# A change to a kernel

A Trainium2 kernel in raw Bass for eight cores. Each change is traced through the code before it is run; then its result is given, and at the end why.

## The inputs

From the reference program:

~~~python
D_MODEL = 1024
BATCH = 8
SEQ = 4096
DEPTH = 2
N_EVEN = (DEPTH + 1) // 2
N_ODD = DEPTH // 2
D_A = D_MODEL // 2
CONV_WIDTH = 31
CONV_PAD = CONV_WIDTH // 2
N_POOL = 4
POOL_WINDOWS = (2, 4, 8, 16)
D_B = D_MODEL // 2
G_POOL = D_B // N_POOL
N_FOURIER = 4
D_C = D_MODEL // 2
H_C = D_C // N_FOURIER
N_SGU = 4
D_D = D_MODEL // 2
H_D = D_D // N_SGU
CHUNK = 128
D_IN_EVEN = 2 * D_A + D_B
D_IN_ODD = D_C + 2 * D_D
D_MIX = D_A + D_B
D_FF = ((8 * D_MODEL // 3 + 255) // 256) * 256
EPS = 1e-6
kernel_name = "hybrid_conv_pool_fourier_sgu_encoder"
def setup_inputs(seed: int = 0) -> dict:
    key = jax.random.key(seed)
    ks = jax.random.split(key, 24)
    f32 = jnp.float32
    nrm = lambda k, shape, scale: jax.random.normal(k, shape, f32) * scale
    return {
        'x': jax.random.normal(ks[0], (BATCH, SEQ, D_MODEL), f32),
        'mix_norm_g': 1.0 + nrm(ks[1], (DEPTH, D_MODEL), 0.02),
        'ffn_norm_g': 1.0 + nrm(ks[2], (DEPTH, D_MODEL), 0.02),
        'ev_w_in': nrm(ks[3], (N_EVEN, D_MODEL, D_IN_EVEN), D_MODEL ** -0.5),
        'ev_conv_w': nrm(ks[4], (N_EVEN, CONV_WIDTH, D_A), CONV_WIDTH ** -0.5),
        'ev_conv_b': nrm(ks[5], (N_EVEN, D_A), 0.02),
        'ev_ln_g': 1.0 + nrm(ks[6], (N_EVEN, D_A), 0.02),
        'ev_ln_b': nrm(ks[7], (N_EVEN, D_A), 0.02),
        'ev_pool_w': nrm(ks[8], (N_EVEN, N_POOL, G_POOL, G_POOL), G_POOL ** -0.5),
        'ev_pool_scale': 1.0 + nrm(ks[9], (N_EVEN, N_POOL, G_POOL), 0.02),
        'ev_w_out': nrm(ks[10], (N_EVEN, D_MIX, D_MODEL), D_MIX ** -0.5),
        'od_w_in': nrm(ks[11], (N_ODD, D_MODEL, D_IN_ODD), D_MODEL ** -0.5),
        'od_fourier_w': nrm(ks[12], (N_ODD, N_FOURIER, H_C, H_C), H_C ** -0.5),
        'od_v_ln_g': 1.0 + nrm(ks[13], (N_ODD, N_SGU, H_D), 0.02),
        'od_v_ln_b': nrm(ks[14], (N_ODD, N_SGU, H_D), 0.02),
        'od_spatial_w': nrm(ks[15], (N_ODD, N_SGU, CHUNK, CHUNK), CHUNK ** -0.5),
        'od_spatial_b': 1.0 + nrm(ks[16], (N_ODD, N_SGU, CHUNK), 0.02),
        'od_w_out': nrm(ks[17], (N_ODD, D_MIX, D_MODEL), D_MIX ** -0.5),
        'ffn_w_gate': nrm(ks[18], (DEPTH, D_MODEL, D_FF), D_MODEL ** -0.5),
        'ffn_w_up': nrm(ks[19], (DEPTH, D_MODEL, D_FF), D_MODEL ** -0.5),
        'ffn_w_down': nrm(ks[20], (DEPTH, D_FF, D_MODEL), D_FF ** -0.5),
        'final_norm_g': 1.0 + nrm(ks[21], (D_MODEL,), 0.02),
    }
~~~

## The kernel

This version passes the check below. Parts that the changes do not touch are left out, as marked.

~~~python
import numpy as np
from contextlib import ExitStack
import concourse.bass as bass
import concourse.mybir as mybir
from concourse.bass_utils import run_bass_kernel_spmd
F32 = mybir.dt.float32
BF16 = mybir.dt.bfloat16
AF = mybir.ActivationFunctionType
ALU = mybir.AluOpType
S = 4096
D = 1024
DFF = 2816
NT = S // 128
NJ = DFF // 128
EPS = 1e-6
NSLOT = 4
class Eng:
    def __init__(self, es, nc, eng, name):
        self.e = eng
# ... lines 20 to 23 left out
    def wait(self, sem, val):
        k = id(sem)
        if self.seen.get(k, 0) >= val:
            return
        self.e.wait_ge(sem, val)
        self.seen[k] = val
# ... lines 30 to 43 left out
class K:
# ... lines 45 to 63 left out
    def take(self, key, lo, hi):
# ... lines 65 to 71 left out
        self.spans.append((lo, hi, d))
        return d
    def buf(self, name, off, shape, dt, n=None):
        sz = 2 if dt == BF16 else 4
        fs = int(np.prod(shape)) * sz
        self.uid += 1
        assert self.base + off + fs * (n or 1) <= self.end, name
        full = [128] + ([n] if n else []) + list(shape)
        t = self.nc.alloc_sbuf_tensor_at("%s_%d" % (name, self.uid), full, dt, offset=self.base + off,
                                          align_bytes=16)
        deps = []
        old = list(self.spans)
        for i in range(n or 1):
            lo, hi = off + i * fs, off + (i + 1) * fs
            d = Dep()
            d.key = (name, i)
            for (l, h, o) in old:
                if l < hi and lo < h:
                    o.dead = True
                    for ev in list(o.w.values()) + list(o.r.values()):
                        put(d.r, ev)
            self.spans.append((lo, hi, d))
            deps.append(d)
        return t, (deps if n else deps[0])
    def lazy(self, name, off, shape, dt, n, parts=None):
        fs = int(np.prod(shape)) * (2 if dt == BF16 else 4)
        self.uid += 1
        t = self.nc.alloc_sbuf_tensor_at("%s_%d" % (name, self.uid), [128, n] + list(shape), dt,
                                         offset=self.base + off, align_bytes=16)
        return t, Lazy(self, name, off, fs, parts)
    def split(self, d, n):
        out = []
        lo, hi = [(l, h) for (l, h, o) in self.spans if o is d][0]
        for i in range(n):
# ... lines 106 to 108 left out
            self.spans.append((lo, hi, x))
            out.append(x)
        return out
    def _pre(self, eng, reads, writes, addw=()):
        assert not any(d.dead for d in list(reads) + list(writes) + list(addw)), "bytes given away"
        for d in reads:
            for ev in d.w.values():
                eng.wait(*ev)
        for d in writes:
            for ev in list(d.w.values()) + list(d.r.values()):
                eng.wait(*ev)
        for d in addw:
            for ev in d.r.values():
                eng.wait(*ev)
    def _post(self, ev, reads, writes, addw=()):
# ... lines 124 to 130 left out
    def op(self, eng, fn, reads=(), writes=(), addw=()):
        self._pre(eng, reads, writes, addw)
        ev = eng.sig(fn(eng.e))
        self._post(ev, reads, writes, addw)
        return ev
    def mm(self, mms, reads=(), writes=(), addw=()):
# ... lines 137 to 139 left out
        for m in mms:
            o, l, r, st, sp = m[:5]
# ... lines 142 to 144 left out
            ins = self.nc.tensor.matmul(o, lhsT=l, rhs=r, start=st, stop=sp)
# ... lines 146 to 182 left out
KB = 1024
# ... lines 184 to 186 left out
def make_consts():
# ... lines 188 to 197 left out
    c["ident"] = np.eye(128, dtype=np.float32)
# ... lines 199 to 216 left out
IN_SHAPES = {
    "x": [NT, 128, D],
    "norm_g": [5, 128, D],
    "ev_w_in": [3, 8, 128, 512], "od_w_in": [3, 8, 128, 512],
    "ev_w_out": [8, 2, 128, 512], "od_w_out": [8, 2, 128, 512],
    "ffn_wgu": [2, NJ, 4, 128, 512],
    "ffn_wd": [2, NJ, 2, 128, 512],
# ... lines 224 to 232 left out
    "ident": [128, 128],
# ... lines 234 to 244 left out
def build():
    nc = bass.Bass("TRN2", target_bir_lowering=False)
    T = {n: nc.dram_tensor(n, s, F32, kind="ExternalInput").ap() for n, s in IN_SHAPES.items()}
    out = nc.dram_tensor("out", [NT, 128, D], F32, kind="ExternalOutput").ap()
    xres = nc.dram_tensor("xres", [NT, 128, D], F32, kind="Internal").ap()
    xr1 = nc.dram_tensor("xr1", [NT, 128, D], F32, kind="Internal").ap()
    xnat = nc.dram_tensor("xnat", [NT, 128, D], F32, kind="Internal").ap()
    hdr = nc.dram_tensor("hdr", [NT, 128, D], BF16, kind="Internal").ap()
    by_phase = lambda a: a.rearrange("(f t) (q p) d -> f p (t q) d", f=2, p=16)
    cdr = nc.dram_tensor("cdr", [S, 512], BF16, kind="Internal").ap()
    with ExitStack() as es:
# ... lines 256 to 267 left out
        k.op(pool, lambda e: e.memset(epsd[:], float(D * EPS)), writes=[d_epsd])
# ... lines 269 to 278 left out
        def load_gbc(idx, off, psum):
            t, d = k.buf("gbc", off, [D], F32)
            k.dma(sp, [(t[:], T["norm_g"][idx])], writes=[d])
# ... lines 282 to 285 left out
            return (o, wr), lambda: k.op(dve, lambda e: e.tensor_scalar(
                out=o, in0=t[:], scalar1=float(np.sqrt(D)), scalar2=None, op0=ALU.mult), reads=[d], writes=wr)
# ... lines 288 to 303 left out
        class Norm:
            def __init__(self, gbc, hb):
                self.gbc, self.d_gbc = gbc or (None, None)
                self.hb = hb
                self.st = {}
            def stat(self, t, ap, dep):
                s = rr("ss", 8)
                h, d_h = self.hb.next()
                self.st[t] = [s, ap, dep, h, d_h]
# ... lines 313 to 315 left out
            def scale(self, t):
                s, ap, dep, h, d_h = self.st[t]
# ... lines 318 to 320 left out
            def tr(self, t):
                h, d_h = self.st[t][3:]
                k.dma(sp, [(BIG[:, t, :, :], h)], reads=[d_h], writes=dB[t], transpose=True)
            def tr_pe(self, t, ident, d_ident, eng=1):
                h, d_h = self.st[t][3:]
                b = k.banks(2)
                pv = ps[:, b:b + 2, :].rearrange("p b (k q) -> p (b k) q", q=128)
                k.mm([(pv[:, kk, :], h[:, kk * 128:(kk + 1) * 128], ident[:], True, True) for kk in range(8)],
                     reads=[d_h, d_ident], writes=[psd[b], psd[b + 1]])
                evac(eng, BIG[:, t, :, :], pv, [psd[b], psd[b + 1]], dB[t])
            def store(self, t):
                h, d_h = self.st[t][3:]
                k.dma(sp, [(by_phase(hdr)[t // 16, t % 16], h)], reads=[d_h], addw=[d_hdr[t // 16]], own=d_h)
        def dma_runs(q, o, i, **kw):
            return k.dma(q, [(o.rearrange("p (b n) -> p b n", n=512), i.rearrange("b p n -> p b n"))], **kw)
        def h_tr(t):
            k.dma(sp, [(BIG[:, t, :, :], hdr[t])], reads=[d_hdr[t // 16]], writes=dB[t], transpose=True)
        def evac(which, o, i, reads, writes=(), addw=()):
# ... lines 339 to 342 left out
        def load_w_in(name, off):
            w, d = k.buf("w_in", off, [8, 512], BF16, 3)
            for i in range(3):
                k.dma(pool, [(w[:, i, :, :], T[name][i].rearrange("k p n -> p k n"))], writes=[d[i]])
            return w, d
        def load_w_out(name, off, after=()):
            w, d = k.buf("w_out", off, [D], BF16, 8)
            for i in (4, 6, 0, 2):
                dma_runs(pool, w[:, i:i + 2, :].rearrange("p k n -> p (k n)"),
                         T[name][i:i + 2].rearrange("k b p n -> (k b) p n"), reads=list(after), writes=d[i:i + 2])
            return w, d
        class Weights:
# ... lines 355 to 358 left out
            def fetch(self, upto):
                while self.n < min(upto, 4 * NJ):
                    s = self.n % NSLOT
                    dma_runs(pool, self.w[:, s].rearrange("p a b c -> p (a b c)"), T["ffn_wgu"][self.l, self.n % NJ],
                             writes=[self.d[s]])
                    self.n += 1
        class OutProj:
            def __init__(self, nrm, wo, d_wo, src, src_dep, dst, dst_dep, xr):
                self.nrm, self.wo, self.d_wo = nrm, wo, d_wo
                self.src, self.src_dep, self.dst, self.dst_dep = src, src_dep, dst, dst_dep
                self.xr = xr
                self.st = {}
            def load(self, t):
                x, d = self.xr.next()
                self.st[t] = [x, d, None]
                k.dma(sp, [(x, self.src(t))], reads=[self.src_dep[t]] if self.src_dep else [], writes=[d])
            def mm(self, t, part=None):
                if self.st[t][2] is None:
                    self.st[t][2] = k.banks(2)
                b = self.st[t][2]
# ... lines 379 to 381 left out
                for nh in range(2):
                    k.mm([(ps[:, b + nh, :], BIG[:, t, kk, :], self.wo[:, kk, nh * 512:(nh + 1) * 512], kk == 4, kk == 3,
                           [self.d_wo[kk]]) for kk in sel],
                         reads=[dB[t][0 if h else 1] for h in hs],
                         **({"addw": [psd[b + nh]]} if part == 1 else {"writes": [psd[b + nh]]}))
            def add(self, t):
                x, d, b = self.st[t]
# ... lines 389 to 391 left out
                self.nrm.stat(t, x, d)
        def ffn(l, W, op, nrm, gfin, xr, src, src_dep, bg=None, pre_down3=None, bgd=None, wdt=None, wd_at=None, pro=None, mid=None):
            last = nrm is None
            wd, d_wd = wdt or k.lazy("wd", 108 * KB, [D], BF16, NJ)
            gT, d_gT2 = k.lazy("gT", 64 * KB, [1024], BF16, NJ, 2)
            tmp, d_tmp = k.buf("tmp", 204 * KB, [512], F32)
            for c in range(4):
                st = {}
                def up(j, tg):
                    s = (c * NJ + j) % NSLOT
                    t0 = c * 8 + tg * 4
                    bl = []
                    for gu in range(2):
                        b = k.banks(1)
                        bl.append(b)
# ... lines 407 to 414 left out
                def s_load(i):
                    t = c * 8 + i
                    x, d = xr.next()
                    st[i] = [x, d, None]
# ... lines 419 to 421 left out
                def s_mm(i):
                    if st[i][2] is None:
                        st[i][2] = k.banks(2)
                    b = st[i][2]
                    if last and c * 8 + i == NT - 1:
                        for c0, c1, bb in last_cols(b):
                            k.mm([(ps[:, bb, 0:c1 - c0], gT[:, j, i * 128:(i + 1) * 128], wd[:, j, c0:c1],
                                   j == 0, j == NJ - 1, [d_gT2[j][i // 4], d_wd[j]]) for j in range(NJ)],
                                 writes=[psd[bb]])
                        return
                    if c == 0 and not last and i < 2:
                        if i == 1:
                            return
                        st[1][2] = k.banks(2)
                        for js in (range(6, NJ), range(6)):
                            for ii in range(2):
                                for nh in range(2):
                                    bb = st[ii][2] + nh
                                    k.mm([(ps[:, bb, :], gT[:, j, ii * 128:(ii + 1) * 128],
                                           wd[:, j, nh * 512:(nh + 1) * 512], j == 6, j == 5,
# ... lines 442 to 444 left out
                    for nh in range(2):
                        k.mm([(ps[:, b + nh, :], gT[:, j, i * 128:(i + 1) * 128], wd[:, j, nh * 512:(nh + 1) * 512],
                               j == 0, j == NJ - 1, [d_gT2[j][i // 4], d_wd[j]]) for j in range(NJ)],
                             writes=[psd[b + nh]])
                def s_add(i):
                    t = c * 8 + i
                    x, d, b = st[i]
# ... lines 452 to 455 left out
                    if not last:
                        k.dma(sp, [(by_phase(xnat)[t // 16, t % 16], x)], reads=[d], addw=[d_xnat[t // 16]], own=d)
                        nrm.stat(t, x, d)
                        nrm.scale(t)
# ... lines 460 to 507 left out
                order += [(j, tg) for j in range(4, NJ) for tg in range(2)]
                steps = {}
                if c < 3:
                    for n in range(8):
                        s = 3 + 2 * n if c == 0 else 1 + (5 * n) // 2
                        t = 8 * (c + 1) + n
                        for pr, (j, fn) in enumerate(((s + 2, op.nrm.scale), (s + 2, op.nrm.tr), (max(0, s - 2), op.load),
                                                      (s + 1, op.mm), (s + 1, op.add))):
                            steps.setdefault(j, []).append((pr, n, fn, t))
                for j, tg in order:
# ... lines 518 to 526 left out
                    W.fetch(c * NJ + j + 1 + NSLOT)
                    for _, _, fn, t in sorted(steps.get(j, []), key=lambda x: x[:2]):
                        fn(t)
                    for n in wd_at.get(j, []) if c == 0 else []:
                        dma_runs(pool, wd[:, n, :], T["ffn_wd"][l, n], writes=[d_wd[n]])
                    if bg is not None:
                        bg(c, j)
                    if j == NJ - 1:
# ... lines 535 to 537 left out
                for i in range(11):
                    if i >= 3 and not last:
                        nrm.store(c * 8 + i - 3)
# ... lines 541 to 548 left out
        xin, d_xin = k.buf("xin", 132 * KB, [D], F32, 4)
        xin2, d_xin2 = k.buf("xin2", 80 * KB, [D], F32, 4)
        ident, d_ident = k.buf("ident", sm0 + 160, [128], BF16)
# ... lines 552 to 557 left out
        k.dma(sp, [(xin[:, 0], T["x"][0])], writes=[d_xin[0]])
        grow, d_grow = k.buf("grow", 170 * KB, [D], F32)
        ones32, d_ones32 = k.buf("ones32", 174 * KB, [128], F32)
        k.op(dve, lambda e: e.memset(ones32[:], float(np.sqrt(D))), writes=[d_ones32])
        k.dma(sp, [(grow[0:1, :], T["norm_g"][0][0:1, :])], writes=[d_grow])
        w_in, d_w1 = k.buf("w_in", 108 * KB, [8, 512], BF16, 3)
        WP, WA, WG = 0, 1, 2
        d_w = [k.split(d, 2) for d in d_w1]
        def w_load(i, h):
            c0, c1 = 256 * h, 256 * h + 256
            k.dma(pool, [(w_in[:, i, :, c0:c1], T["ev_w_in"][i].rearrange("k p n -> p k n")[:, :, c0:c1])],
                  writes=[d_w[i][h]])
        def n_load(t):
            x, d = x_at(t)
            gate = [] if t < 8 else [d_w[WA][1]] if t < 10 else d_w[WP]
            k.dma(pool if t < 8 else sp, [(x, T["x"][t])], reads=gate, writes=[d])
        k.dma(pool, [(ident[:], T["ident"])], writes=[d_ident])
        for t in range(1, 4):
            n_load(t)
        w_load(WG, 0)
        k.op(act, lambda e: e.activation(out=silw[:, 0:2], in_=silw[:, 0:2], func=AF.Sigmoid), writes=[d_silw])
        def warmup(n):
            b = k.banks(1)
            k.mm([(ps[:, b, :], warm[:, 0:128], warm[:], True, True) for _ in range(n)], reads=[d_warm],
                 writes=[psd[b]])
        warmup(12)
# ... lines 584 to 586 left out
        hb3, hb2 = ring("hb", 148 * KB, [D], BF16, 3), ring("hb2", 98 * KB, [D], BF16, 2)
        nrm = Norm(gbc0, Ring(hb3.s + hb2.s))
# ... lines 589 to 599 left out
        U, d_U = k.lazy("U", 64 * KB, [64, 16, 8], BF16, 2)
        k.op(dve, lambda e: e.memset(onesr[:], 1.0), writes=[d_onesr])
        def late_consts(t):
            if t == 9:
                dma_runs(pool, wsh[:].rearrange("p a b -> p (a b)"), T["ev_conv"], writes=[d_wsh])
            if t == 12:
                k.dma(pool, [(maskf[:], T["mask"])], writes=[d_mask])
                k.dma(pool, [(brow[0:1, :], T["ev_conv_b"])], writes=[d_brow])
                k.dma(pool, [(pwT[:], T["ev_pool_wT"])], writes=[d_pwT])
                k.dma(act, [(evec[:], T["ev_vec"])], writes=[d_evec])
                for v in (0, 272):
                    k.op(pool, lambda e: e.memset(UT[:, :, :, v:v + 16], 0.0), addw=[x for d in d_UT for x in d])
        def n_stat(t):
            nrm.stat(t, *x_at(t))
# ... lines 614 to 619 left out
        def pq_out(tq, g, b, eng=0):
            hi = tq // 4
            evac(eng, BIG[:, 4 * tq:4 * tq + 4, 4 * hi + g, :], ps[:, b, :].rearrange("p (t q) -> p t q", t=4),
# ... lines 623 to 627 left out
        def ag(t):
            hf, p = divmod(t, 16)
            bl = []
            for w in (WG, WA):
                b = k.banks(1)
                bl.append(b)
# ... lines 634 to 648 left out
        def gate(t, h):
            b = half_mm(WG, t, h)
# ... lines 651 to 654 left out
        def val(t, h):
            b = half_mm(WA, t, h)
            s = sgs[t, h]
            k.op(dve, lambda e: e.tensor_tensor(out=U[:, 0, 32 * h:32 * h + 32, t, :],
                                                in0=sgh[:, s, :].rearrange("q (g c) -> q g c", c=8),
                                                in1=ps[:, b, 0:256].rearrange("q (g c) -> q g c", c=8), op=ALU.mult),
                 reads=[d_sgh[s], psd[b]], addw=[d_U[0]])
# ... lines 662 to 665 left out
        def tt(o, a, b_, op, reads, writes=(), addw=()):
            k.op(dve, lambda e: e.tensor_tensor(out=o, in0=a, in1=b_, op=op), reads=reads, writes=writes, addw=addw)
        def pool_units(f, bufs, edge, d_edge, sub, d_sub, left):
# ... lines 669 to 677 left out
            for sl in range(2):
                q0 = 64 * sl
                for g in range(4):
# ... lines 681 to 686 left out
                        tt(S0[:, 0:15, ja:jb], X(0, 15, g, qa, qb), X(1, 16, g, qa, qb), ALU.add, dX(0, 16),
                           writes=[dS0])
                        n = 64 - ja + (1 if sl == 0 else 0)
                        tt(S0[:, 15, ja:ja + n], X(15, 16, g, qa, qa + n).rearrange("p o q -> p (o q)"),
                           X(0, 1, g, qa + 1, qa + 1 + n).rearrange("p o q -> p (o q)"), ALU.add, dX(0, 16), addw=[dS0])
                        if sl == 1:
                            if f == 0:
                                r0 = BIG[:, 16:32, 4 + g, 0]
                                rd = [dB[16 + o][1] for o in range(7)]
                                tt(S0[:, 0:6, 65], r0[:, 0:6], r0[:, 1:7], ALU.add, rd, addw=[dS0])
                                tt(S0[:, 15:16, 64], X(15, 16, g, 127, 128).rearrange("p o q -> p (o q)"), r0[:, 0:1],
                                   ALU.add, rd + dX(15, 16), addw=[dS0])
                            else:
                                k.op(dve, lambda e: e.memset(S0[:, 0:15, 65:66], 0.0), addw=[dS0])
                                k.op(dve, lambda e: e.tensor_copy(out=S0[:, 15, 64:65], in_=X(15, 16, g, 127, 128)
                                                                  .rearrange("p o q -> p (o q)")),
                                     reads=dX(15, 16), addw=[dS0])
                        if col is not None:
                            k.op(dve, lambda e: e.memset(S0[:, 0:(15 if col == 0 else 8), 0:1], 0.0), addw=[dS0])
                            x0 = X(0, 1, g, q0, q0 + 1).rearrange("p o q -> p (o q)")
                            if col == 0:
                                k.op(dve, lambda e: e.tensor_copy(out=S0[:, 15, 0:1], in_=x0), reads=dX(0, 1),
                                     addw=[dS0])
                            else:
                                h, d_h = col
                                tt(S0[:, 8:15, 0], h[:, 0:7], h[:, 1:8], ALU.add, [d_h], addw=[dS0])
                                tt(S0[:, 15, 0:1], h[:, 7:8], x0, ALU.add, [d_h] + dX(0, 1), addw=[dS0])
                    units.append(first)
                    cur, nxt = (S0, dS0), (S1, dS1)
                    sh = 2
                    while sh < w:
                        def level(cur=cur, nxt=nxt, sh=sh):
                            (a, da), (b_, db) = cur, nxt
                            tt(b_[:, 0:16 - sh, :], a[:, 0:16 - sh, :], a[:, sh:16, :], ALU.add, [da], writes=[db])
                            tt(b_[:, 16 - sh:16, 0:65], a[:, 16 - sh:16, 0:65], a[:, 0:sh, 1:66], ALU.add, [da],
                               addw=[db])
                        units.append(level)
                        cur, nxt = nxt, cur
                        sh *= 2
                    def final(sl=sl, q0=q0, g=g, w=w, half=half, cur=cur):
                        S, dS = cur
                        out_ = lambda o0, o1, qa, qb: BIG[:, 16 * f + o0:16 * f + o1, 4 + g, qa:qb]
                        wr = lambda o0, o1: [dB[16 * f + o][1] for o in range(o0, o1)]
                        def fin(o0, o1, s_ap):
                            k.op(dve, lambda e: e.scalar_tensor_tensor(
                                out=out_(o0, o1, q0, q0 + 64), in0=s_ap, scalar=1.0 / w, in1=X(o0, o1, g, q0, q0 + 64),
                                op0=ALU.mult, op1=ALU.subtract), reads=[dS] + dX(o0, o1), addw=wr(o0, o1))
                        e0, e1, qe, rc = (0, half, 0, edge[:, g, 0, 0:half]) if f == 0 else \
                            (17 - half, 16, 127, edge[:, g, 1, 0:half - 1])
                        on = sl == f and e1 > e0
                        if on:
                            sp_ = S[:, 16 - half:16, 0] if f == 0 else S[:, 17 - w:16 - half, 64]
                            n = e1 - e0
                            tt(sub[:, 0:n], sp_, rc, ALU.mult, [dS, d_edge], writes=[d_sub])
                            tt(sub[:, 0:n], sub[:, 0:n], BIG[:, 16 * f + e0:16 * f + e1, 4 * hi + g, qe], ALU.subtract,
                               dX(e0, e1), writes=[d_sub])
                        fin(half, 16, S[:, 0:16 - half, 1:65])
                        fin(0, half, S[:, 16 - half:16, 0:64])
                        if on:
                            k.op(dve, lambda e: e.tensor_copy(out=BIG[:, 16 * f + e0:16 * f + e1, 4 + g, qe],
                                                              in_=sub[:, 0:n]), reads=[d_sub], writes=wr(e0, e1))
                    units.append(final)
            return units
        def ptmp(off):
            S, d = k.buf("psum_w", off, [16, 66], F32, 2)
            ed, d_ed = k.buf("pedge", off + 8448, [4, 2, 8], F32)
# ... lines 753 to 786 stand in the diff
        val(3, 0)
        n_stat(5)
        gate(0, 1)
        gate(1, 1)
        nrm.tr_pe(4, ident, d_ident, 0)
        nrm.scale(5)
        gate(2, 1)
        gate(3, 1)
        n_stat(6)
        gate(4, 0)
        val(4, 0)
        nrm.tr_pe(5, ident, d_ident, 1)
        n_load(8)
        n_load(9)
        for t in range(4):
            val(t, 1)
        nrm.scale(6)
        n_stat(7)
        gate(4, 1)
        nrm.tr_pe(6, ident, d_ident, 0)
        val(4, 1)
        nrm.scale(7)
        ag(5)
        nrm.tr_pe(7, ident, d_ident, 1)
        ni = [8]
        def norm_step():
            i = ni[0]
            ni[0] += 1
            if 10 <= i + 2 < NT:
                n_load(i + 2)
            if 8 <= i - 3 < NT:
                nrm.tr(i - 3)
            if 8 <= i - 1 < NT:
                nrm.scale(i - 1)
            if i < NT:
                n_stat(i)
        norm_step()
        ag(6)
        norm_step()
        pq(0)
        norm_step()
        norm_step()
        units = []
        for t in range(7, NT):
            while ni[0] < min(t + 6, NT + 3):
                norm_step()
            ag(t)
            late_consts(t)
            if 16 <= t < 24:
                u_tr(0, t - 16)
            if t % 4 == 3 and 7 <= t < 24:
                pq(t // 4)
            if t == 16:
                bufs, ed, d_ed, su, d_su = ptmp(158 * KB)
                units = pool_units(0, bufs, ed, d_ed, su, d_su, lambda sl, g: 0 if sl == 0 else None)
                for g in range(4):
                    k.op(dve, lambda e: e.tensor_copy(out=hx[:, g, :], in_=BIG[:, 8:16, g, 127]),
                         reads=[dB[o][0] for o in range(8, 16)], addw=[d_hx])
            if 17 <= t < 30:
                for fn in units[:2]:
                    fn()
                units = units[2:]
        for i in range(8):
            u_tr(1, i)
        W01, d_W01 = k.buf("Wc", 96 * KB, [4, 48, 8], BF16, 2)
        k.nb = 8
        pq(6)
# ... lines 854 to 871 left out
        def conv(i, blk):
# ... lines 873 to 876 left out
            for gl in range(4):
                for dq in range(3):
                    c0 = 15 + dq + 128 * blk
                    mms.append((ps[:, b, gl * 128:(gl + 1) * 128], UT[:, i // 2, 4 * (i % 2) + gl, c0:c0 + 128],
# ... lines 881 to 928 left out
        def ln_silu(n):
            t0, t1 = groups[n]
            if n < LN_PE:
                b = k.banks(2)
                for t in range(t0, t1):
                    v, d_v = lnv[t]
                    k.mm([(ps[:, b + t - t0, c * 128:(c + 1) * 128], v[:, c * 128:(c + 1) * 128], ident[:], True, True)
                          for c in range(4)], reads=[d_v, d_ident], writes=[psd[b + t - t0]])
# ... lines 937 to 941 left out
            for c in range(4):
                k.op(act, lambda e: e.activation(out=BIG[:, t0:t1, c, :], in_=BIG[:, t0:t1, c, :], func=AF.Silu,
                                                 scale=evec[:, 0, c:c + 1], bias=evec[:, 1, c:c + 1]),
                     reads=[d_evec], writes=[dB[t][0] for t in range(t0, t1)])
        def wfold(g):
            b = k.banks(2)
            for nh in range(2):
                k.mm([(ps[:, b + nh, :], pwT[:, g, :], wo[:, 4 + g, nh * 512:(nh + 1) * 512], True, True)],
                     reads=[d_pwT, d_wo[4 + g]], writes=[psd[b + nh]])
            for nh in range(2):
                evac(nh, wo[:, 4 + g, nh * 512:(nh + 1) * 512], ps[:, b + nh, :], [psd[b + nh]],
                     **({"writes": [d_wo[4 + g]]} if nh == 0 else {"addw": [d_wo[4 + g]]}))
        z0, d_z0 = k.buf("z0", 64 * KB, [512], F32, 16)
        z1, d_z1 = k.buf("z1", 120 * KB, [512], F32, 16)
        z, d_z = [z0, z1], [d_z0, d_z1]
        k.op(act, lambda e: e.activation(out=silw[:, 0:2], in_=silw[:, 0:2], func=AF.Silu), writes=[d_silw])
        wo, d_wo = load_w_out("ev_w_out", 152 * KB, d_UT[6] + d_UT[7])
        gbc1, gscale1 = load_gbc(1, 116 * KB, False)
        wgen(2)
        for i in range(12):
            conv(i, 0)
            conv(i, 1)
            wgen(i + 3)
            if i == 7:
                gscale1()
            if i >= 8:
                wfold(i - 8)
        Wf = Weights(0, 168 * KB)
        xr3, d_xr3 = k.buf("xr", 184 * KB, [D], F32, 3)
        slots = [(xr3[:, i], d_xr3[i]) for i in range(3)]
        xr = Ring(slots)
        xpro = Ring(list(slots))
        nrm1 = Norm(gbc1, None)
        op = OutProj(nrm1, wo, d_wo, lambda t: T["x"][t], None, xres, d_xres, xpro)
        for t in range(3):
            op.load(t)
        conv(12, 0)
        wgen(15)
        vnl = ring("vn", 104 * KB, [512], BF16, 4)
        vn = vnl
        for i in range(13, 16):
            conv(i, 0)
        ln_stat(0)
        conv(12, 1)
        ln_norm(0)
        ln_stat(1)
        conv(13, 1)
        conv(14, 1)
        conv(15, 1)
        ln_norm(1)
        vnh = ring("vnh", 196 * KB, [512], BF16, 4)
        vn = Ring(vnl.s[2 * 0:] + vnh.s)
        vn.n = vnl.n
        vt31, d_vt31 = k.buf("vn31", sm + 256, [512], BF16)
        vn31 = (vt31[:], d_vt31)
        nrm1.hb = ring("hbp", 96 * KB, [D], BF16, 4)
        def prologue(op, npre, loaded, feed, pre0=0, lead=0):
            for t in range(loaded or 0):
                x, d = op.xr.next()
                op.st[t] = [x, d, None]
            for t in range(loaded or 0, min(len(op.xr.s), 8) if loaded is not None else 0):
                op.load(t)
            feed(-2)
            for t in range(pre0, npre):
                op.mm(t, 0)
            for t in range(lead):
                op.mm(t, 0)
# ... lines 1009 to 1015 stand in the diff
                late = npre and i % 2
                if 2 <= i < 7 and not late:
                    op.nrm.tr_pe(i - 2, ident, d_ident, 0)
                op.add(i)
                if 2 <= i < 7 and late:
                    op.nrm.tr_pe(i - 2, ident, d_ident, 1)
                if i:
                    scale(i - 1)
                feed(i)
            def pro(j, after):
                if after:
                    return
                if j == 0:
                    scale(7)
                if j < 3:
                    op.nrm.tr_pe(5 + j, ident, d_ident, 0)
                if j == 3:
                    feed(99)
                    op.xr = xr
            return pro
        def feed0(i):
            if i == -2:
                op.mm(0, 0)
# ... lines 1039 to 1046 stand in the diff
                ln_norm(2)
                ln_stat(3)
            if i in (0, 3):
# ... lines 1050 to 1055 stand in the diff
                ln_silu(3)
            if i == 99:
                k.nb = 6
                gps = ps[:, 6:8, :].rearrange("p b n -> p (b n)")
                k.op(dve, lambda e: e.tensor_copy(out=gps, in_=gbc1[0]), reads=gbc1[1], writes=[psd[6], psd[7]])
                nrm1.gbc, nrm1.d_gbc = gps, [psd[6], psd[7]]
                nrm1.hb = hbr
        pro = prologue(op, 2, None, feed0, 1)
        hbr = ring("hb", 196 * KB, [D], BF16, 2)
        vn = vnl
        nrm2 = Norm(None, hbr)
        w1 = {}
        def pre1():
            w1["w"], w1["d"] = load_w_in("od_w_in", 160 * KB)
        pu = []
        def pool_next(n):
            for _ in range(n):
                if pu:
                    pu.pop(0)()
        def mid0(c, j):
            if c:
                return
            if j >= 11:
                pool_next(1)
            if j in (4, 6, 8, 10):
                ln_silu(2 + j // 2)
                ln_stat(6 + j // 2, 0)
        def bg0(c, j):
            if c == 2 and 3 <= j < 19:
                h_tr(j - 3)
            if c:
                return
            if j == 4:
                bufs, ed, d_ed, su, d_su = ptmp(108 * KB)
                h2, d_h2 = k.buf("hx2", 117 * KB, [4, 8], BF16)
                for g in range(4):
                    k.op(dve, lambda e: e.tensor_copy(out=h2[:, g, :], in_=BIG[:, 24:32, 4 + g, 63]),
                         reads=[dB[16 + o][1] for o in range(8, 16)], addw=[d_h2])
                pu.extend(pool_units(1, bufs, ed, d_ed, su, d_su,
                                     lambda sl, g: (hx[:, g, :], d_hx) if sl == 0 else (h2[:, g, :], d_h2)))
            if j in (5, 7, 9, 10) or j >= 11:
                pool_next(1 if j < 11 else 2)
            for n in range(4):
                if j == 2 * n + 2:
                    ln_norm(4 + n)
                if j == 2 * n + 5:
                    ln_norm(8 + n)
                if j == 2 * n + 1:
                    ln_stat(4 + n)
                if j == 2 * n + 4:
                    ln_stat(8 + n, 1)
            if j == 10:
                (nrm2.gbc, nrm2.d_gbc), w1["g"] = load_gbc(2, 200 * KB, False)
            if j == 14:
                w1["g"]()
        wd_at = {19: list(range(6))}
        for n in range(6, NJ):
            wd_at.setdefault(6 + (2 * (n - 6)) // 3, []).append(n)
        def bgd0(c, i):
            if c == 0:
                for t in range(16 + 3 * (i - 1), min(19 + 3 * (i - 1), NT)):
                    if t >= 16:
                        vn_tr(t)
                if i >= 5 and i % 2 == 1 and i < 9:
                    ln_silu(8 + (i - 5) // 2)
                if i >= 9:
                    ln_silu(8 + i - 7)
        ffn(0, Wf, op, nrm2, None, xr, xres, d_xres, bg0, pre1, bgd=bgd0, wd_at=wd_at, pro=pro, mid=mid0)
# ... lines 1124 to 1151 left out
        def od_consts(i):
            if i == 10:
                k.dma(pool, [(cs128[:], T["cs128"])], writes=[d_cs])
                k.dma(pool, [(fw[:], T["od_fourier_w"])], writes=[d_fw])
                k.dma(pool, [(f32m[:], T["f32m"])], writes=[d_f32])
            if i == 13:
                k.dma(pool, [(swT[:], T["od_spatial_wT"])], writes=[d_swT])
                k.dma(pool, [(sel8[0:8, :], T["sel8"])], writes=[d_sel8])
                k.dma(pool, [(sb8[0:8, :], T["od_spatial_b"])], writes=[d_sb8])
                k.dma(pool, [(blT[0:8, :], T["od_vln_b"])], writes=[d_blT])
                k.dma(act, [(vln[:], T["od_vln"])], writes=[d_vln])
# ... lines 1163 to 1188 left out
        def od_map():
# ... lines 1190 to 1192 left out
            sbt.append((t_, d_))
# ... lines 1194 to 1253 left out
        def ev2(o, i, reads, writes=(), addw=()):
# ... lines 1255 to 1265 left out
        def f_mix(h, bs=range(0, 32, 2)):
            for b0 in bs:
                b = k.banks(1)
                mms = []
                for i in range(2):
# ... lines 1271 to 1274 left out
                    mms.append((o, A[:, fr, :], m3[:, h, 0:2, :], True, one))
                    if not one:
                        mms.append((o, A[:, 16 + fr, :], m3[:, h, 2:4, :] if f < 16 else m3[:, h, 4:6, :], False, True))
                k.mm(mms, reads=d_A + [d_m3], writes=[psd[b]])
                ev2(Y[:, b0 // 2], ps[:, b, :].rearrange("p (b d) -> p b d", b=2), [psd[b]], [d_Y[b0 // 2]])
        def f_gcs(h):
            for b0 in range(0, 32, 4):
                b = k.banks(1)
                mms = []
                for i in range(4):
                    y = Y[:, (b0 + i) // 2, i % 2, :]
                    mms.append((ps[:, b, i * 128:(i + 1) * 128], y[:, 0:128], gcs[:, 0, b0 + i, :], True, False))
                    mms.append((ps[:, b, i * 128:(i + 1) * 128], y[:, 128:256], gcs[:, 1, b0 + i, :], False, True))
                k.mm(mms, reads=[d_Y[b0 // 2], d_Y[b0 // 2 + 1], d_gcs], writes=[psd[b]])
                ov = BIG[:, :, h, :].rearrange("d t (a b) -> d t a b", b=32)[:, :, :, b0:b0 + 4]
                ev2(ov, ps[:, b, :].rearrange("d (b t a) -> d t a b", b=4, a=4), [psd[b]],
                    addw=[dB[t][0] for t in range(NT)])
        def f_first(n):
            if n < 4:
                f_s1(0, range(8 * n, 8 * n + 8, 4))
            else:
                f_mix(0, range(8 * (n - 4), 8 * (n - 4) + 8, 2))
        def f_gcs_part(h, b0):
            b = k.banks(1)
            mms = []
            for i in range(4):
                y = Y[:, (b0 + i) // 2, i % 2, :]
                mms.append((ps[:, b, i * 128:(i + 1) * 128], y[:, 0:128], gcs[:, 0, b0 + i, :], True, False))
                mms.append((ps[:, b, i * 128:(i + 1) * 128], y[:, 128:256], gcs[:, 1, b0 + i, :], False, True))
            k.mm(mms, reads=[d_Y[b0 // 2], d_Y[b0 // 2 + 1], d_gcs], writes=[psd[b]])
            ov = BIG[:, :, h, :].rearrange("d t (a b) -> d t a b", b=32)[:, :, :, b0:b0 + 4]
            ev2(ov, ps[:, b, :].rearrange("d (b t a) -> d t a b", b=4, a=4), [psd[b]],
                addw=[dB[t][0] for t in range(NT)])
        sv_next = [0]
        def sv_upto(n):
            while sv_next[0] < n:
                sv(sv_next[0])
                sv_next[0] += 1
        for i in range(8):
            c_proj(i)
            h_tr(16 + i)
            od_consts(i + 8)
        for i in range(NT):
            if i == 3:
                od_setup()
            if i < 8:
                c_proj(8 + i)
                h_tr(24 + i)
            elif i < 16:
                c_proj(2 * i)
                c_proj(2 * i + 1)
            if i == 15:
                k.dma(sp, [(ctm[:].rearrange("p g c -> p (g c)"), cdr.rearrange("(p g) c -> p (g c)", g=32))],
                      reads=[d_cdr], writes=[d_ctm])
                A, d_A1 = k.buf("A", 160 * KB, [32, 128], BF16)
                d_A = k.split(d_A1, 8)
                Y, d_Y = k.buf("Y", 144 * KB, [2, 256], BF16, 16)
            if i in (16, 18):
                dma_runs(pool, gcs[:, (i - 16) // 2].rearrange("p a b -> p (a b)"), T["gcs"][(i - 16) // 2],
                         **{"writes" if i == 16 else "addw": [d_gcs]})
            u_quarter(i // 4, i % 4)
            v_proj(i)
            if i == 4:
                od_map()
            if i >= 1:
                v_stat(i - 1)
                v_rs1(i - 1)
            if i > 4:
                sv_upto(min(i - 2, 2 * i - 8))
            if i >= 20 and i % 2 == 0:
                f_first((i - 20) // 2)
            if i >= 1:
                v_nmr(i - 1)
            if i >= 2:
# ... lines 1349 to 1354 stand in the diff
        sv_upto(NT - 2)
        f_first(7)
        v_norm(NT - 1)
        sv_upto(NT - 1)
        f_s1(1)
        for n in range(8):
# ... lines 1361 to 1369 stand in the diff
                f_s1(h + 1)
            f_gcs(h)
            if h < 3:
                f_mix(h + 1, range(0, 12, 2))
# ... lines 1374 to 1383 stand in the diff
                    k.dma(sp, [(xpt[:, i], xnat[i])], reads=[d_xnat[0]], writes=[d_xpt[i]])
        Wf = Weights(1, 152 * KB)
        xr3, d_xr3 = k.buf("xr", 184 * KB, [D], F32, 3)
        slots = [(xr3[:, i], d_xr3[i]) for i in range(3)]
        xr = Ring(slots)
        xpro = Ring([(xpt[:, i], d_xpt[i]) for i in range(4)] + slots)
        hbp = ring("hbp", 88 * KB, [D], BF16, 4)
        op = OutProj(Norm(gbc3, hbp), wo, d_wo, lambda t: xnat[t], [d_xnat[t // 16] for t in range(NT)], xr1, d_xr1,
                     xpro)
        def feed1(i):
            if i in (0, 3):
                Wf.fetch(2 + 2 * (i // 3))
            if i == 99:
                op.nrm.hb = hbr
        pro = prologue(op, 0, 4, feed1, lead=1)
        hbr = ring("hb", 196 * KB, [D], BF16, 2)
        gfin, gsf = load_gbc(4, 200 * KB, False)
        def bg1(c, j):
            if c == 0 and j == 14:
                gsf()
        ffn(1, Wf, op, None, gfin, xr, xr1, d_xr1, bg1, wdt=wdt,
            wd_at={3 + i: [j] for i, j in enumerate(list(range(10)) + list(range(18, NJ)))}, pro=pro)
        k.barrier()
    return nc
def _rep(v, n=128):
    return np.ascontiguousarray(np.broadcast_to(np.asarray(v, np.float32).reshape(1, -1), (n, v.size)))
def prep_inputs(inputs):
    f = lambda a: np.ascontiguousarray(np.asarray(a, dtype=np.float32))
    g = {}
    mg, fg, fin = f(inputs["mix_norm_g"]), f(inputs["ffn_norm_g"]), f(inputs["final_norm_g"])
    g["norm_g"] = np.stack([_rep(mg[0]), _rep(fg[0]), _rep(mg[1]), _rep(fg[1]), _rep(fin)], axis=0)
    def win(w, order):
        v = f(w)[0].reshape(8, 128, 3, 512)[:, :, order]
        return np.ascontiguousarray(v.transpose(2, 0, 1, 3))
    g["ev_w_in"] = win(inputs["ev_w_in"], [2, 0, 1])
    g["od_w_in"] = win(inputs["od_w_in"], [0, 1, 2])
    for n in ("ev_w_out", "od_w_out"):
        g[n] = np.ascontiguousarray(f(inputs[n])[0].reshape(8, 128, 2, 512).transpose(0, 2, 1, 3))
    wg = f(inputs["ffn_w_gate"]).reshape(2, 8, 128, NJ, 128)
    wu = f(inputs["ffn_w_up"]).reshape(2, 8, 128, NJ, 128)
    gu = np.stack([wg, wu], axis=0).transpose(1, 4, 3, 0, 2, 5).reshape(2, NJ, 128, 4, 512)
    g["ffn_wgu"] = np.ascontiguousarray(gu.transpose(0, 1, 3, 2, 4))
    g["ffn_wd"] = np.ascontiguousarray(f(inputs["ffn_w_down"]).reshape(2, NJ, 128, 2, 512).transpose(0, 1, 3, 2, 4))
    cw = f(inputs["ev_conv_w"])[0]
    pad = np.zeros((31 + 64, 512), np.float32)
    pad[32:63] = cw
    p, c, gg, dq, o = np.ix_(np.arange(16), np.arange(8), np.arange(64), np.arange(3), np.arange(16))
    g["ev_conv"] = runs(pad[16 * (dq - 1) + p - o + 15 + 32, 8 * gg + c].reshape(128, 64 * 48))
    g["ev_conv_b"] = f(inputs["ev_conv_b"])[0].reshape(1, 512)
    vecs = np.stack([f(inputs["ev_ln_g"])[0], f(inputs["ev_ln_b"])[0], f(inputs["ev_pool_scale"])[0].reshape(512)])
    g["ev_vec"] = np.ascontiguousarray(vecs.reshape(3, 4, 128).transpose(2, 0, 1))
    g["ev_pool_wT"] = np.ascontiguousarray(f(inputs["ev_pool_w"])[0].transpose(2, 0, 1))
    g["od_fourier_w"] = np.ascontiguousarray(f(inputs["od_fourier_w"])[0].transpose(1, 0, 2))
    g["od_vln"] = np.ascontiguousarray(f(inputs["od_v_ln_g"])[0].reshape(4, 128).T)
    vb = f(inputs["od_v_ln_b"])[0].reshape(4, 128)
    g["od_vln_b"] = np.stack([vb, np.ones_like(vb)], axis=1).reshape(8, 128)
    sw = f(inputs["od_spatial_w"])[0]
    g["od_spatial_wT"] = np.ascontiguousarray(sw.transpose(2, 0, 1))
    sb = np.zeros((4, 2, 4, 128), np.float32)
    for h in range(4):
        sb[h, 1, h] = f(inputs["od_spatial_b"])[0][h]
    g["od_spatial_b"] = sb.reshape(8, 512)
    g.update(make_consts())
    return g
_NC_CACHE = {}
def kernel(**inputs):
    x = np.asarray(inputs["x"], dtype=np.float32)
# ... lines 1451 to 1455 left out
    for b in range(8):
        m = dict(shared)
        m["x"] = np.ascontiguousarray(x[b].reshape(2, 128, 16, D).transpose(0, 2, 1, 3)).reshape(NT, 128, D)
        in_maps.append(m)
    res = run_bass_kernel_spmd(nc, in_maps, core_ids=list(range(8)))
    outs = [np.asarray(r["out"], dtype=np.float32).reshape(S, D) for r in res.results]
    return np.stack(outs, axis=0)
~~~

## The check

Each version is built for the chip and then run in the instruction-level simulator with its race detector on. The run must end, and the outputs must be finite and agree with the reference within bounds. A version can fail by a data race, a semaphore race, a deadlock, NaN or inf, wrong values, a read of memory that it has not written, or a refusal by the build. The simulator fills memory that was never written with NaN and refuses most reads of bytes that still belong to an earlier tile. The race detector takes semaphore waits and drains, with what follows from them, as order. Queue order serves between TensorE's matmuls and transposes, except in the row-tile case below; on another engine it does not order a compute instruction's write after an earlier compute instruction's read, whatever the distance. It also counts as data races, when nothing orders them, two engines on one PSUM bank and 32-partition quadrant, reads included; two matmuls from different row tiles of one tiling mode into one bank and quadrant; and two Pool instructions in which different Q7 cores both read or both write the same 16 partitions, the cores being counted from each operand's start partition. A wait on an engine's compute instruction covers its earlier compute instructions. Most reads of SBUF or PSUM bytes last written under another tensor's name are refused, padding included.

## Change 1, to the kernel above

~~~diff
--- before.py
+++ after.py
@@ -753,34 +753,35 @@
             su, d_su = k.buf("psub", off + 8704, [8], F32)
             k.dma(sp, [(ed[:], T["pedge"])], writes=[d_ed])
             return [(S[:, 0], d[0]), (S[:, 1], d[1])], ed, d_ed, su, d_su
-        def tr_in(t):
+        def tr_in(t, eng):
             nrm.scale(t)
-            nrm.tr_pe(t, ident, d_ident, t % 2)
+            nrm.tr_pe(t, ident, d_ident, eng)
+        warmup(6)
         n_stat(0)
         w_load(WA, 0)
         n_stat(1)
-        tr_in(0)
-        warmup(3)
+        tr_in(0, 0)
+        warmup(7)
+        n_stat(2)
+        n_stat(3)
+        w_load(WG, 1)
+        tr_in(1, 0)
+        warmup(5)
         n_load(4)
-        n_stat(2)
-        tr_in(1)
-        warmup(3)
-        w_load(WG, 1)
-        n_stat(3)
+        w_load(WA, 1)
         n_load(5)
-        w_load(WA, 1)
         n_load(6)
         n_load(7)
         w_load(WP, 0)
         w_load(WP, 1)
         gate(0, 0)
         gate(1, 0)
-        tr_in(2)
-        tr_in(3)
+        tr_in(2, 0)
+        tr_in(3, 1)
+        val(0, 0)
+        val(1, 0)
         gate(2, 0)
         n_stat(4)
-        val(0, 0)
-        val(1, 0)
         gate(3, 0)
         nrm.scale(4)
         val(2, 0)
@@ -1009,7 +1010,7 @@
             feed(-1)
             def scale(t):
                 op.nrm.scale(t)
-                if t + len(op.xr.s) < 8:
+                if t + len(op.xr.s) < 8 and t + len(op.xr.s) not in op.st:
                     op.load(t + len(op.xr.s))
             for i in range(8):
                 op.mm(i, 1 if i < max(npre, lead) else None)
@@ -1039,8 +1040,9 @@
                 ln_silu(0)
                 ln_stat(2)
                 xpt, d_xpt = k.buf("xp", 108 * KB, [D], F32, 2)
-                for n in range(2):
-                    xpro.s.append((xpt[:, n], d_xpt[n]))
+                xpz, d_xpz = k.buf("xpz", 68 * KB, [D], F32, 1)
+                xpro.s.extend([(xpt[:, n], d_xpt[n]) for n in range(2)] + [(xpz[:, 0], d_xpz[0])])
+                for n in range(3):
                     op.load(3 + n)
             if i == -1:
                 ln_silu(1)
@@ -1050,6 +1052,10 @@
                 Wf.fetch(2 + 2 * (i // 3))
             if i == 0:
                 ln_norm(3)
+                xpz, d_xpz = k.buf("xpy", 72 * KB, [D], F32, 2)
+                for n in range(2):
+                    xpro.s.append((xpz[:, n], d_xpz[n]))
+                    op.load(6 + n)
             if i == 1:
                 ln_silu(2)
             if i == 3:
@@ -1349,6 +1355,7 @@
                 v_norm(i - 2)
         v_stat(NT - 1)
         v_rs1(NT - 1)
+        wo, d_wo = load_w_out("od_w_out", 168 * KB)
         f_first(6)
         v_norm(NT - 2)
         v_nmr(NT - 1)
@@ -1361,9 +1368,11 @@
             f_gcs_part(0, 4 * n)
             if n == 3:
                 sv_upto(NT)
+                wdt = k.lazy("wd", 108 * KB, [D], BF16, NJ)
+                for j in range(10, 18):
+                    dma_runs(pool, wdt[0][:, j, :], T["ffn_wd"][1, j], writes=[wdt[1][j]])
         gbc3, gscale3 = load_gbc(3, 202 * KB, True)
         f_mix(1)
-        wo, d_wo = load_w_out("od_w_out", 168 * KB)
         k.nb = 6
         for h in range(1, 4):
             if h < 3:
@@ -1374,10 +1383,6 @@
                 if h == 1:
                     gscale3()
                 f_mix(h + 1, range(12, 32, 2))
-            if h == 1:
-                wdt = k.lazy("wd", 108 * KB, [D], BF16, NJ)
-                for j in range(10, 18):
-                    dma_runs(pool, wdt[0][:, j, :], T["ffn_wd"][1, j], writes=[wdt[1][j]])
             if h == 2:
                 xpt, d_xpt = k.buf("xp", 72 * KB, [D], F32, 4)
                 for i in range(4):
~~~

### Trace

1. The hunks in order.
- Hunk 1: `tr_in` takes an evacuation engine. Warmups become 6, 7 and 5. `n_stat(3)` moves before `tr_in(1, 0)`, and `n_load(4)` and the `w_load` calls shift. `val(0, 0)` and `val(1, 0)` move before `gate(2, 0)`. It touches the `hb` ring, xin, PSUM banks and the pool queue.
- Hunk 2: `scale` in the prologue gains `not in op.st`.
- Hunk 3: `xpz` (4 KiB at 68 KiB) joins `xpro`, and `op.load` runs for 3, 4 and 5.
- Hunk 4: `xpy` (2 x 4 KiB at 72 KiB) joins `xpro`, and loads 6 and 7 are issued.
- Hunks 5 and 6: `wo` loads at 168 KiB earlier, and `wdt` is made at `n == 3`.
- Hunk 7: the old `wdt` block is removed.

2. Hunk 1, the `hb` ring. Does a tile's `h` slot get reused before its transpose? `Ring(hb3.s + hb2.s)` has five slots. Statistics 0 to 4 take slots 0 to 4. `n_stat(5)` takes slot 0, which `tr_in(0, 0)` has read, and `_pre` adds its wait. `n_stat(4)` takes slot 4, fresh. `rr("ss", 8)` has at most five statistics in use here. This closes.

3. Hunk 1, loads. `n_stat(2)` and `n_stat(3)` need x tiles 2 and 3, issued by `for t in range(1, 4): n_load(t)` earlier. `n_load(4)` precedes `n_stat(4)`, and `n_load(5)` still precedes `n_stat(5)`. For t < 8 `gate = []`, so the pool queue waits on no weight. TensorE work depends only on earlier pool DMAs, which do not depend on that same work, so no cycle appears.

4. Hunk 1, gates. `val(t, h)` reads `sgs[t, h]`, which `gate(t, h)` must have set. `gate(0, 0)` and `gate(1, 0)` stand before `val(0, 0)` and `val(1, 0)`. Fewer `sgh` slots are open than before, since two values are consumed before `gate(2, 0)`. The WA half 0 is loaded by `w_load(WA, 0)`, after `n_stat(0)`. `gate(0, 0)` reads BIG tile 0, written by `tr_in(0, 0)`. This closes.

5. Hunk 1, banks. `warmup` takes `k.banks(1)` and writes `psd[b]`; `tr_pe` takes two banks and writes both deps. Each reuse waits through `psd`. The body of `banks` is left out; mixtures of one and two are common in the printed code. `warm` was already read by `warmup(12)`, so the reads are of written bytes. Engine codes 0 and 1 both occur in the old `t % 2`.

6. Hunk 3, bytes. Who owns 68 to 72 KiB? `z0` sits at 64 KiB with 2 KiB per slot, so these are slots 2 and 3. The convolution makes 32 channels per `i` and 16 tiles per `blk`, so a slot is a tile. The groups body is left out, but `ln_silu` uses two banks with bank `b + t - t0`, and `vn` and `ln_silu` run to group 11: 4 groups of two tiles and 8 of three give 8 + 24 = 32. Groups 0 and 1 are then tiles 0 to 3. `ln_norm(0)` and `ln_norm(1)` run before the prologue, and `ln_silu` reads `lnv`, not z. So `z0` 2 and 3 are finished at `feed(-2)`, and `buf` carries their readers into `d.r`, on which the load waits.

7. Hunk 4, bytes. 72 to 80 KiB are `z0` slots 4 to 7, groups 2 and 3. `ln_norm(2)` belongs to the block at `i == -1` (its own line there is left out, but `ln_norm(2)` directly precedes `ln_stat(3)`), and `ln_norm(3)` stands one line above the new `buf`. Group 4 starts at tile 8, 80 KiB. This closes on `ln_norm(3)`.

8. Ring arithmetic. `xpro` starts with three slots and three loads, n = 3. At -2 it has six slots, so loads 3, 4, 5 take indices 3, 4, 5. At i = 0 it has eight, and loads 6, 7 take indices 6, 7. `scale(0)` first runs at i = 1, where `0 + 8 < 8` is false, so it loads nothing. No tile is loaded twice, and each slot holds one tile. `op.add(3)` follows its load at -2; `op.add(6)` follows its load at i = 0.

9. Does the switch `op.xr = xr` come too late? With eight slots the ring would give `slots[0]` to tile 8, and a fresh `xr` would give `slots[0]` again to tile 9. `op.load(8)` belongs to step j = 1. Two printed facts settle the order. `tr_pe(5 + j)` for j = 0 to 2 feeds tiles needed by every tg = 1 product, so `pro(0..3)` belongs to a sweep with tg = 0 over j < 4. `W.fetch(c * NJ + j + 1 + NSLOT)` overwrites the slot of j, so it and the steps beside it run after tg = 1. The switch therefore comes before step 1, and tile 8 takes `xr` slot 0, whose tile 0 is finished. The lines between are left out.

10. Lazy `gT` at 64 KiB, 2 KiB per j. `xpz` lies under j = 2, 3; `xpy` under j = 4 to 7. Is any x read after being given away? Tile 5 in `xpz` is scaled in the prologue at i = 6. Tile 7 in `xpy[1]` (76 to 80 KiB, j = 6, 7) is scaled by `scale(7)` at `pro(0)`, before j = 6. `tr_pe` reads `h`, not x. The store of x is a reader in the dep, and `take` inherits overlapping events in the same fashion as `buf` (its body is partly left out). Closed by `if j == 0: scale(7)`.

11. Second prologue. `loaded=4`, seven slots: loads 4, 5, 6, then `scale(0)` loads 7, which is not in `op.st`. The guard changes nothing there.

12. Hunk 5, `wo` at 168 to 184 KiB. `od_w_in` at 160 KiB has three 8 KiB slots: c at 160, u at 168, v at 176. `A` takes 160 to 168 only at i = 15, after the last `c_proj`. The u and v weights are read by `u_quarter` and `v_proj` through i = 31. The new load follows the loop, so both are done in program order and `buf` passes their readers to `writes=d[i:i + 2]`. The code after it (`f_first`, `v_norm`, `v_nmr`, `sv`) follows the projections. Nothing else could live there while u and v were live, and no printed line between allocates there.

13. Hunk 6, `wdt`. Slots 10 to 17 are 128 to 144 KiB. `sv_upto(NT)` precedes it. What follows and used to precede the load, apart from `load_gbc(3, 202 * KB, True)` and `gscale3()`, is `f_gcs_part` for n = 4 to 7, `f_mix(1)`, `f_s1(2)`, `f_gcs(1)` and `f_mix(2)`. The same functions ran for h = 2, 3 after the old place, so ctm, A, m3, gcs and the Y ring cannot share bytes 128 to 144. `Y` at 144 to 160 KiB is untouched by these slots. The pool waits only on the earlier users of these bytes, which need no later pool DMA. `wdt` is defined before its use in `ffn(1, ...)`.

14. Names. `xpz` is bound in `feed0`, a local of each call, and the ring holds slices already evaluated. Three new DMA deps may need three more semaphores; the allocation is left out.

15. Weighing. No fault follows from the printed lines. The riskiest new access is tile 7's x at 76 to 80 KiB, laid over z and under `gT`; `ln_norm(3)` and `scale(7)` close its two ends. What remains is the left-out placement of the od scratch and the semaphore budget. The forecast is a pass.

Verdict before the run: it passes the check (chance of passing: 80 in 100).

### Result

The version passed the check. It also gave the right result on a Trainium2 chip.

## Why change 1 passed

A near version failed with a semaphore race:

~~~text
SemaphoreRace: DVE (I-3399) waits for semaphore $180 ds76 >= 16, which can be met by SP (I-3077) (incremented it to 16) and also by SP (I-3168) (incremented it to 32): on hardware the wait may pass after either.
~~~

From that version to this one:

~~~diff
--- before.py
+++ after.py
@@ -1053,5 +1053,5 @@
             if i == 0:
                 ln_norm(3)
-                xpz, d_xpz = k.buf("xpz", 72 * KB, [D], F32, 2)
+                xpz, d_xpz = k.buf("xpy", 72 * KB, [D], F32, 2)
                 for n in range(2):
                     xpro.s.append((xpz[:, n], d_xpz[n]))
~~~

The easiest place to break is the semaphore behind the new residual loads, not the bytes they land in. `buf` sets `d.key = (name, i)`. In the passing version `"xpz"` with one slot gives `("xpz", 0)`, used for tile 5, and `"xpy"` with two slots gives `("xpy", 0)` and `("xpy", 1)` for tiles 6 and 7. The three keys differ.

The near version named the second buffer `"xpz"` too, so tiles 5 and 6 both had `("xpz", 0)`. The only differing line is that string, and the message shows one semaphore, `ds76`, taken to 16 by I-3077 and to 32 by I-3168. The DMA body is left out; that the key picks the semaphore follows from the diff and the message together. The two are likely the loads of tiles 5 and 6, and DVE I-3399 likely `op.add(5)`.

Tile 6 is loaded in `feed0(0)`, before `op.add(5)` at `i = 5`, so both loads can be in flight when `>= 16` is tested. The message's rule is that either increment may meet the wait; the Trainium skill's DMA page likewise asks for one semaphore per in-flight slot. `"xp"` is also reused, but its first loads are consumed by the layer-0 prologue before the layer-1 loads. The near version on a chip: not run.

The trace in hindsight. Steps 6 to 10 carried the forecast: bytes, ring indices and order of the new x slots do hold. The real risk was missed. Step 14 considered `xpz` only as a local binding and the semaphore budget, not the string that becomes `d.key`; its worry about three more semaphores is settled by the pass, and three separate keys are what these loads need.

Step 7 is false in "its own line there is left out": `ln_norm(2)` is printed, directly after `ln_silu(1)` under `if i == -1:`. Its conclusion stands.

Step 6's count of four groups of two tiles and eight of three does not fit the printed lines. It puts tiles 16 to 19 in groups 6 and 7, whose `ln_silu` runs in `mid0`, while `vn_tr` takes tiles from 16 on only in `bgd0`, whose index fits the later `for i in range(11)` loop. Groups 8 to 11 also get `ln_stat` in two parts, so eight groups of two and four of four fit better. Groups 0 to 3 are tiles 0 to 7 either way, so the conclusions of steps 6 and 7 stand.

Group sizes in step 6, the sweep order in step 9, and the readers assumed in steps 12 and 13 rested on left-out lines. The pass leaves no fault there for this version, without proving each inference.

To carry over. When a change adds a buffer in a builder that keys dependencies by name and index, check that, where a reader waits for the first DMA's count alone, any later DMA on the same key is ordered after that reader's wait, or after the first DMA's own completion.
